# A change to a kernel

A Trainium2 kernel in raw Bass. Each change is traced through the code before it is run; then its result is given, and at the end why.

## The inputs

From the reference program:

~~~python
D_MODEL = 1024
BATCH = 1
SEQ = 128
DEPTH = 2
DEC_BATCH = 1
DEC_SEQ = 128
PAST_LEN = 128
GRID_W = 64
A_HEADS = 8
A_KV_HEADS = 2
A_HEAD_DIM = 64
A_WINDOW = 128
A_BLOCK = 128
ROPE_BASE = 10000.0
B_HEADS = 4
B_HEAD_DIM = 64
B_DECAY_RANK = 64
B_AAA_RANK = 64
B_GATE_RANK = 128
B_GN_EPS = 64e-5
C_HEADS = 4
C_KEY_DIM = 32
C_VAL_DIM = 64
C_GATE_RANK = 16
C_GATE_NORM = 16.0
C_CHUNK = 64
D_FF = 2816
N_EXPERTS = 8
TOP_K = 2
D_FF_EXPERT = 3584
LN_EPS = 1e-5
DN_ALPHA = (2.0 * DEPTH) ** 0.25
DN_BETA = (8.0 * DEPTH) ** -0.25
A_Q_W = A_HEADS * A_HEAD_DIM
A_KV_W = A_KV_HEADS * A_HEAD_DIM
B_W = B_HEADS * B_HEAD_DIM
C_K_W = C_HEADS * C_KEY_DIM
C_V_W = C_HEADS * C_VAL_DIM
IN_SPLITS = (A_Q_W, A_KV_W, A_KV_W, B_W, B_W, B_W, C_K_W, C_K_W, C_V_W, C_V_W, D_MODEL, D_MODEL, D_MODEL)
IN_W = sum(IN_SPLITS)
NEG_INF = -1e30
F32 = jnp.float32
kernel_name = "hybrid_prefix_swa_rwkv7_gla_diffusion_step"
~~~

The reference program's inputs, by name, type and shape:

~~~text
x_prompt: float32 [1, 128, 1024]
x_sample: float32 [1, 128, 1024]
cache_attn_k: float32 [1, 2, 128, 2, 64]
cache_attn_v: float32 [1, 2, 128, 2, 64]
state_rwkv: float32 [1, 2, 2, 4, 64, 64]
state_gla: float32 [1, 2, 2, 4, 32, 64]
c: float32 [1, 1024]
c_ctx: float32 [1024]
w_ada: float32 [2, 1024, 6144]
b_ada: float32 [2, 6144]
w_in: float32 [2, 1024, 5376]
attn_sink: float32 [2, 8]
rwkv_w0: float32 [2, 2, 256]
rwkv_w_a: float32 [2, 2, 1024, 64]
rwkv_w_b: float32 [2, 2, 64, 256]
rwkv_a0: float32 [2, 2, 256]
rwkv_a_a: float32 [2, 2, 1024, 64]
rwkv_a_b: float32 [2, 2, 64, 256]
rwkv_g_a: float32 [2, 1024, 128]
rwkv_g_b: float32 [2, 128, 256]
rwkv_k_k: float32 [2, 256]
rwkv_k_a: float32 [2, 256]
rwkv_r_k: float32 [2, 4, 64]
rwkv_ln_g: float32 [2, 256]
rwkv_ln_b: float32 [2, 256]
gla_gate_a: float32 [2, 2, 1024, 16]
gla_gate_b: float32 [2, 2, 16, 128]
gla_gate_bias: float32 [2, 2, 128]
gla_norm_g: float32 [2, 64]
w_up_a: float32 [2, 512, 1024]
w_up_b: float32 [2, 256, 1024]
w_up_c: float32 [2, 256, 1024]
w_out: float32 [2, 1024, 1024]
ln1_g: float32 [2, 1024]
ln1_b: float32 [2, 1024]
ln2_g: float32 [2, 1024]
ln2_b: float32 [2, 1024]
ffn_w_gate: float32 [1, 1024, 2816]
ffn_w_up: float32 [1, 1024, 2816]
ffn_w_down: float32 [1, 2816, 1024]
moe_router: float32 [1, 1024, 8]
moe_w_gate: float32 [1, 8, 1024, 3584]
moe_w_up: float32 [1, 8, 1024, 3584]
moe_w_down: float32 [1, 8, 3584, 1024]
~~~

## The kernel

This version passes the check below. Parts that the changes do not touch are left out, as marked.

~~~python
from contextlib import ExitStack
import numpy as np
import concourse.bass as bass
from concourse import mybir
ALU = mybir.AluOpType
ACT = mybir.ActivationFunctionType
AX = mybir.AxisListType
F32 = mybir.dt.float32
U32 = mybir.dt.uint32
P = 128
D = 1024
KC = D // P
TOK = 2 * P
L = 2
TW = 256
RING = 6
FF = 2816
FFE = 3584
NE = 8
# ... lines 20 to 26 stand in the diff
LEVELS = 6
SMALL = ["decay_rate", "gate_gla"]
# ... lines 29 to 37 stand in the diff
    row, col = t[:, None], t[None, :]
    parts = []
    def add(name, a):
        CST[name] = (sum(x.shape[1] for x in parts), a.shape[1])
        parts.append(a.astype(np.float32))
    add("ident", row == col)
    add("ones", np.ones((P, P)))
    add("mean_d", np.full((P, P), 1.0 / D))
    add("blk", row // 64 == col // 64)
    add("blkm", (row // 64 == col // 64) / 64.0)
# ... lines 48 to 50 left out
    for d, (inc, exc, cen) in enumerate([(le, lt, first), (ge, gt, second)]):
        add(f"tri{d}", np.concatenate([inc * 1.0 - cen, exc * 1.0 - cen], 1) * decay)
        add(f"trig{d}", (inc * 1.0 - cen) / 16.0)
        add(f"cen{d}", cen * decay)
        add(f"ceng{d}", cen / 16.0)
        add(f"mask{d}", np.concatenate([exc, exc, inc, inc], 1))
        pair = (row // 2 == col // 2) & (row != col)
        add(f"lv0T{d}", -1.0 * (exc & pair))
        add(f"lv0{d}", -1.0 * (exc.T & pair))
    for j in range(1, LEVELS + 1):
        add(f"lv{j}", (row // 2 ** (j + 1) == col // 2 ** (j + 1)) & (row // 2 ** j != col // 2 ** j))
# ... lines 62 to 65 left out
    add("cos", np.cos(ang))
    add("sin", np.sin(ang))
    same = row // 32 == col // 32
    add("rot", 1.0 * (same & (row + 16 == col)) - 1.0 * (same & (row == col + 16)))
    add("hm64", (t[:, None] // 64 == np.arange(2)[None]))
    add("hm32", (t[:, None] // 32 == np.arange(4)[None]))
    add("iota8", np.broadcast_to(np.arange(8), (P, 8)))
    return np.concatenate(parts, 1)
NCST = build_constants().shape[1]
def build_program(nc, ins, outs):
    ctx = ExitStack()
    with ctx:
        def sb(name, shape, dt=F32):
            return ctx.enter_context(nc.sbuf_tensor(name, shape, dt))
        used_names = {}
        def sem(name):
            if name not in used_names:
                used_names[name] = ctx.enter_context(nc.semaphore(name))
            return used_names[name]
        ring = sb("ring", [P, RING, KC * TW])
        cst = sb("cst", [P, NCST])
        xT = sb("xT", [P, KC, TOK])
        hT = sb("hT", [P, KC, TOK])
        cT = sb("cT", [P, KC, 2])
        cS = sb("cS", [P, KC, 2])
        bada = sb("bada", [P, L, 48])
        mod = sb("mod", [P, L, 48, 2])
        lnp = sb("lnp", [P, L, 4, KC])
        rv = sb("rv", [P, L, 15])
        omk = sb("omk", [P, L, 2])
        w0row = sb("w0row", [1, L, 512])
        glbrow = sb("glbrow", [1, L, 256])
        sinkB = sb("sinkB", [P, L, 8])
# ... lines 99 to 106 left out
        router = sb("router", [P, KC, NE])
# ... lines 108 to 119 left out
        cv = sb("cv", [P, 2, 256])
        ogs = sb("ogs", [P, 2, TOK])
        oaT = sb("oaT", [P, 4, TOK])
        obT = sb("obT", [P, 2, TOK])
        ocT = sb("ocT", [P, 2, TOK])
# ... lines 125 to 136 stand in the diff
        def shaped(v, shape):
            names = "abcd"[:len(shape)]
            if len(shape) < 2:
                return v
            return v.rearrange(f"p ({' '.join(names)}) -> p {' '.join(names)}",
                               **{k: n for k, n in zip(names[:-1], shape[:-1])})
        def carver(area, size, start=0):
            at = [start]
            def cut(*shape):
                a, n = at[0], int(np.prod(shape))
                assert a + n <= size, (a, n, size)
                at[0] = a + n
                return shaped(area[:, a:a + n], shape)
            return cut
        def bk(i, *shape):
            return shaped(bank[i][:, 0:int(np.prod(shape))], shape)
# ... lines 153 to 160 left out
        gT, bonT, Vn, yT, rtmp, rtmp2 = (cut(2, TOK) for _ in range(6))
        Bc, KcR = [cut(2, P) for _ in range(2)], [cut(2, P) for _ in range(2)]
        cut = carver(wide, WIDE)
        KR = [cut(2, 2, 2, P) for _ in range(2)]
        MTQ = [cut(2, 2, 2, P) for _ in range(2)]
        AKQ = [cut(2, 2, 2, P) for _ in range(2)]
        shared = 1024 * 6
        Tm, TmT = [cut(4, P) for _ in range(2)], [cut(4, P) for _ in range(2)]
        Xs, nU = [cut(256) for _ in range(2)], [cut(256) for _ in range(2)]
# ... lines 170 to 172 left out
        Ep, En = [cut(2, 2, P) for _ in range(2)], [cut(2, P) for _ in range(2)]
# ... lines 174 to 183 left out
        merged, mtmp, yLN, rstd = cut(KC, TOK), cut(KC, TOK), cut(KC, TOK), cut(TOK)
        cut = carver(work, WORK)
        hid, sgt = [cut(2, TOK) for _ in range(2)], [cut(2, TOK) for _ in range(2)]
# ... lines 187 to 191 left out
        def w_tile(l, name):
            w_in = ins["w_in"][l].rearrange("(c p) n -> p c n", p=P)
            if name == "decay_rate":
                return [((slice(None), 64 * d + 128 * a, 64), ins[w][l, d].rearrange("(c p) n -> p c n", p=P))
                        for a, w in enumerate(["rwkv_w_a", "rwkv_a_a"]) for d in range(2)]
# ... lines 197 to 204 left out
            t = PROJ.index(name) - len(SMALL)
            return [((slice(None), 0, TW), w_in[:, :, t * TW:(t + 1) * TW])]
        def slot8(s):
            return ring[:, s, :].rearrange("p (c n) -> p c n", c=KC)
        def slot2(s):
            return ring[:, s, :].rearrange("p (c n) -> p c n", c=2)
# ... lines 211 to 221 stand in the diff
        evac_at, n = {}, {"act": 0, "dve": 0}
        for name in PROJ:
            n[EVAC[name]] += 1
            evac_at[name] = (EVAC[name], n[EVAC[name]])
        EV_ACT, EV_DVE = n["act"], n["dve"]
        def evacuated(eng, l, name):
            who, k = evac_at[name]
            eng.wait_ge(sem(f"ev_{who}"), (EV_ACT if who == "act" else EV_DVE) * l + k)
        def dense_loop(eng, unit):
            for par in range(2):
                unit(0, par, par, par, True)
            with eng.Fori(1, DENSE_UNITS // 2) as i:
# ... lines 234 to 236 left out
        def moe_loop(eng, unit):
            for par in range(2):
                unit(0, par, par, par, True)
            with eng.Fori(1, EXPERT_UNITS // 2) as i:
                for par in range(2):
                    unit(0, i * 2 + par, i * 2 + par, par)
            with eng.Fori(1, NE) as e:
                with eng.Fori(0, EXPERT_UNITS // 2) as i:
# ... lines 245 to 247 left out
        def _(sp):
            for name, dst in [("cT", cT), ("cst", cst), ("xT", xT), ("bada", bada), ("lnp", lnp), ("rv", rv),
                              ("w0row", w0row), ("glbrow", glbrow), ("sinkB", sinkB), ("router", router)]:
                sp.dma_start(dst[:], ins[name]).then_inc(sem("params_in"), 16)
            def layer_params(l):
                if l > 0:
                    sp.wait_ge(sem("gla_out"), l)
                for name, dst in [("wbB", wbB), ("abB", abB), ("gbw", gbw), ("glb", glb), ("s0r", s0r),
                                  ("s0g", s0g), ("kcT", kcT), ("vc", vc)]:
# ... lines 257 to 285 stand in the diff
                        j0 = 2 * int(name[-1])
                        wa = ins["w_up_a"][l].rearrange("(g j d) n -> g d j n", g=2, j=4)
                        for g in range(2):
                            sp.dma_start(slot2(s)[64 * g:64 * g + 64], wa[g, :, j0:j0 + 2, :]).then_inc(full, 16)
                    else:
                        if name in ("up_b", "up_c"):
                            w = ins["w_" + name][l]
                        else:
                            w = ins["w_out"][l][int(name[-1]) * 256:int(name[-1]) * 256 + 256, :]
                        sp.dma_start(slot2(s), w.rearrange("(c p) n -> p c n", p=P)).then_inc(full, 16)
            def unit_loads(kind, u, par, gate, up, down):
# ... lines 297 to 304 stand in the diff
            mixer_tiles(0)
            dg = ins["ffn_w_gate"][0].rearrange("(c p) n -> p c n", p=P)
            du = ins["ffn_w_up"][0].rearrange("(c p) n -> p c n", p=P)
            dd = ins["ffn_w_down"][0].rearrange("(u c p) n -> p u c n", p=P, c=2)
            def dense_unit(e, r, u, par, first=False):
                cols = bass.ds(u * TW, TW)
                unit_loads("dense", None if first else u, par, dg[:, :, cols], du[:, :, cols],
                           dd[:, bass.ds(u, 1)].rearrange("p u c n -> p (u c) n"))
            dense_loop(sp, dense_unit)
# ... lines 314 to 318 left out
            def moe_unit(e, r, u, par, first=False):
                cols = bass.ds(r * TW, TW)
                unit_loads("moe", None if first else u, par,
                           mg[:, bass.ds(e, 1), :, cols].rearrange("p e c n -> p (e c) n"),
                           mu[:, bass.ds(e, 1), :, cols].rearrange("p e c n -> p (e c) n"),
                           md[:, bass.ds(u, 1)].rearrange("p u c n -> p (u c) n"))
            moe_loop(sp, moe_unit)
            sp.wait_ge(sem("y_ready"), 1)
            sp.dma_start(outs["yT"], xT[:]).then_inc(sem("stored"), 16)
            sp.wait_ge(sem("stored"), 16)
        @block.gpsimd
        def _(pool):
            for l in range(L):
                evacuated(pool, l, "kv")
# ... lines 333 to 346 left out
        def _(pe):
            mm = nc.tensor.matmul
            ident = C("ident")
            def acc(out, pairs, **kw):
                for n, (a, b) in enumerate(pairs):
# ... lines 352 to 365 stand in the diff
                for name in names:
# ... lines 367 to 372 stand in the diff
                    w = slot8(s)
                    if name == "kv":
                        acc(b[:, 0, :], [(w[:, c, 0:P], hT[:, c, :]) for c in range(KC)])
                        for st in range(2):
                            last = acc(bank[i % 2][:, 256 + P * st:384 + P * st],
                                       [(hT[:, c, P * st:P * st + P], w[:, c, P:2 * P]) for c in range(KC)])
                    elif name == "cv":
                        for st in range(2):
                            last = acc(b[:, st, :], [(hT[:, c, P * st:P * st + P], w[:, c, :]) for c in range(KC)])
                    elif name == "gate_gla":
                        acc(b[:, 0, :], [(w[:, c, 0:P], hT[:, c, :]) for c in range(KC)])
                        last = acc(b[0:32, 1, :], [(w[:, c, P:P + 32], hT[:, c, :]) for c in range(KC)])
                    else:
                        for h in range(2):
                            last = acc(b[:, h, :], [(w[:, c, P * h:P * h + P], hT[:, c, :]) for c in range(KC)])
                    last.then_inc(sem("tile_used"), 1)
            def attention(l):
                evacuated(pe, l, "kv")
                pe.wait_ge(sem("layer_in"), 128 * (l + 1))
                mm(bank[2][:, :], C("rot"), qT[:, :, P:TOK], start=True, stop=True)
                mm(bank[3][:, 0:P], C("rot"), kT[:, P:TOK], start=True, stop=True).then_inc(sem("rot_done"), 1)
                pe.wait_ge(sem("attn_in"), l + 1)
                for j in range(4):
                    mm(bank[4 + j][:, :], qL[:, j, :], kxL[:, :, :], start=True, stop=True)
# ... lines 397 to 400 left out
                for n in range(24):
                    src = pL[:, n // 2, P * (n % 2):P * (n % 2) + P] if n < 16 else pP[:, n - 16, :]
                    b = 4 + n // 4 if n < 16 else 2 + (n - 16) // 4
                    last = nc.tensor.transpose(bk(b, 4, P)[:, n % 4, :], src, ident)
# ... lines 405 to 418 left out
            def rwkv_inputs(l):
                pe.wait_ge(sem("attn_out"), l + 1)
                evacuated(pe, l, "gate_gla")
                evacuated(pe, l, "bv")
                for st in range(2):
                    mm(bank[2 + st][:, :], tanhT[:, P * st:P * st + P], wbB[:, :], start=True, stop=False)
                    mm(bank[2 + st][:, :], C("ones")[0:1, :], w0row[:, l, :], start=False, stop=True)
# ... lines 426 to 433 left out
                mm(bank[7][:, :], C("blk"), rtmp, start=True, stop=True).then_inc(sem("kk_norm"), 1)
                pe.wait_ge(sem("rw_act"), l + 1)
                for st in range(2):
                    for c in range(2):
                        last = nc.tensor.transpose(bk(2, 2, 2, P)[:, st, c, :], vT[:, c, P * st:P * st + P], ident)
                last.then_inc(sem("vn_done"), 1)
                pe.wait_ge(sem("bonus_in"), l + 1)
                mm(bank[3][:, :], C("blk"), rtmp2, start=True, stop=True).then_inc(sem("bonus_sum"), 1)
                pe.wait_ge(sem("bonus_out"), l + 1)
            def rwkv_stream(l, st):
                k = 2 * l + st + 1
                for d in range(2):
                    for c in range(2):
                        last = mm(bk(2 + d, 2, 256)[:, c, :], sigz[:, st, 256 * d + P * c:256 * d + P * c + P],
                                  C(f"tri{d}"), start=True, stop=True)
                if st == 1:
                    for d in range(2):
                        for c in range(2):
                            last = mm(bank[4][:, 2 * d + c:2 * d + c + 1],
                                      sigz[:, st, 256 * d + P * c:256 * d + P * c + P], C(f"cen{d}"),
# ... lines 454 to 456 left out
                for d in range(2):
# ... lines 458 to 460 left out
                    for c in range(2):
                        mm(bank[2 + c][:, :], Bc[d][:, c, :], KR[d][:, c, :, :, :], start=True, stop=True)
                        mm(bank[4 + c][:, :], KcR[d][:, c, :], KR[d][:, c, :, :, :], start=True, stop=True)
# ... lines 464 to 468 left out
                for j in range(1, LEVELS + 1):
                    n = (k - 1) * LEVELS + j
                    for d in range(2):
                        if j == 1:
                            pe.wait_ge(sem("mats_read"), 2 * k)
                        else:
                            pe.wait_ge(sem(f"inv_T{d}"), n - 1)
                        for h in range(4):
# ... lines 477 to 490 stand in the diff
                        c, i = h // 2, h % 2
                        out = bank[2 + d][:, 64 * h:64 * h + 64]
                        pairs = [(AKQ[d][:, c, 0, i, :], Vn[:, st, 64 * h:64 * h + 64])]
                        if st == 1:
                            pairs.append((KR[d][:, c, 0, i, :], s0c[:, 2 * d + c, :]))
                        last = acc(out, pairs)
                    last.then_inc(sem("x_done"), 1)
                for d in range(2):
                    pe.wait_ge(sem("xs_ready"), 2 * (k - 1) + d + 1)
                    for h in range(4):
                        last = mm(bank[4 + d][:, 64 * h:64 * h + 64], TmT[d][:, h, :], Xs[d][:, 64 * h:64 * h + 64],
# ... lines 502 to 504 left out
                for c in range(2):
                    for i in range(2):
# ... lines 507 to 513 left out
                        last = acc(bk(6, 2, P)[64 * i:64 * i + 64, c, :], pairs)
                last.then_inc(sem("y_done"), 1)
                if st == 0:
                    pe.wait_ge(sem("k2_ready"), l + 1)
                    for x in range(2):
                        for e in range(4):
                            last = nc.tensor.transpose(bk(2 + x, 4, P)[:, e, :], K2T[:, x, e, :], ident)
                    last.then_inc(sem("k2T_done"), 1)
                    pe.wait_ge(sem("k2n_ready"), l + 1)
                    for d in range(2):
                        for c in range(2):
                            last = acc(bk(7, 4, P)[:, 2 * d + c, :],
# ... lines 526 to 530 left out
            def rwkv_norm(l):
                mm(bank[2][:, :], C("blkm"), yT[:, :, :], start=True, stop=True).then_inc(sem("gn_mean"), 1)
                pe.wait_ge(sem("gn_sq"), l + 1)
                mm(bank[3][:, :], C("blkm"), rtmp, start=True, stop=True).then_inc(sem("gn_var"), 1)
            def gla(l):
                pe.wait_ge(sem("rwkv_out"), l + 1)
                evacuated(pe, l, "cog")
                for st in range(2):
                    mm(bk(2, 2, 256)[:, st, :], glaT[:, P * st:P * st + P], glb[:, :], start=True, stop=False)
                    last = mm(bk(2, 2, 256)[:, st, :], C("ones")[0:1, :], glbrow[:, l, :], start=False, stop=True)
# ... lines 541 to 543 left out
                for st in range(2):
                    for d in range(2):
                        mm(bk(3, 4, P)[:, 2 * st + d, :], lgv[:, st, d, :], C(f"trig{d}"), start=True, stop=True)
                for d in range(2):
                    last = mm(bank[4][:, d:d + 1], lgv[:, 1, d, :], C(f"ceng{d}"), start=True, stop=True)
                last.then_inc(sem("gcum_done"), 1)
                pe.wait_ge(sem("gq_ready"), l + 1)
                for x in range(4):
                    last = mm(bank[4 + x][:, :], KcG[:, x, :], Qx[:, x, :, :], start=True, stop=True)
# ... lines 553 to 572 left out
                mm(bank[5][:, :], C("blkm"), gsq, start=True, stop=True).then_inc(sem("gms_done"), 1)
            def rows_outer(l, tiles, src, first_bank):
                n = 0
                for name in tiles:
                    s, full = fills[(l, name)]
                    pe.wait_ge(sem(f"mix_full{s}"), full)
# ... lines 579 to 584 left out
                    last.then_inc(sem("tile_used"), 1)
# ... lines 586 to 595 left out
            def layer_norm(n):
                pe.wait_ge(sem("ln_y"), n + 1)
                acc(bank[0][:, 0:TOK], [(C("mean_d"), yLN[:, m, :]) for m in range(KC)]).then_inc(sem("ln_mean"), 1)
                pe.wait_ge(sem("ln_sq"), n + 1)
                acc(bank[1][:, 0:TOK], [(C("mean_d"), mtmp[:, m, :]) for m in range(KC)]).then_inc(sem("ln_var"), 1)
            def gate_up(kind, par, k):
                pe.wait_ge(sem(f"{kind}_full{3 * par}"), k * 16)
# ... lines 603 to 605 left out
                pe.wait_ge(sem(f"{kind}_full{3 * par + 1}"), k * 16)
# ... lines 607 to 609 left out
                last.then_inc(sem(f"{kind}_gu_used"), 1)
            def down(kind, par, k, hid_count):
                pe.wait_ge(sem(f"{kind}_full{3 * par + 2}"), k * 16)
                pe.wait_ge(sem(f"{kind}_hid"), hid_count)
                for c in range(2):
                    for m in range(KC):
                        last = mm(bk(4 + m // 2, 2, TOK)[:, m % 2, :], slot2(3 * par + 2)[:, c, P * m:P * m + P],
                                  hid[par][:, c, :], start=False, stop=False, skip_group_check=True)
                last.then_inc(sem(f"{kind}_d_used"), 1)
            def channel_mixer(l):
                pe.wait_ge(sem("h_ready"), 2 * l + 2)
                kind, units = ("dense", DENSE_UNITS) if l == 0 else ("moe", MOE_UNITS)
                if l == 1:
                    for st in range(2):
                        last = acc(bank[st][:, 0:NE], [(hT[:, c, P * st:P * st + P], router[:, c, :])
                                                       for c in range(KC)])
                    last.then_inc(sem("logits_done"), 1)
                    pe.wait_ge(sem("diag_ready"), 1)
                    for st in range(2):
                        for q in range(2):
                            last = mm(bank[4 + 2 * st + q][:, :], C("ones"), diag[:, st, 4 * q:4 * q + 4, :],
# ... lines 631 to 633 left out
                for b in range(4):
                    mm(bank[4 + b][:, :], zeros[:, 0:P], zeros[:, :], start=True, stop=False,
                       skip_group_check=True)
                gate_up(kind, 0, 1)
                def turn(i):
                    for par in (1, 0):
                        if par == 0 or not isinstance(i, int):
                            pe.wait_ge(sem(f"{kind}_hid"), i * 2 + (0 if par else 1))
                        gate_up(kind, par, i + (1 if par else 2))
                        down(kind, 1 - par, i + 1, i * 2 + (1 if par else 2))
                turn(0)
                with pe.Fori(1, (units - 1) // 2) as i:
                    turn(i)
                if units % 2 == 0:
                    pe.wait_ge(sem(f"{kind}_hid"), units - 2)
                    gate_up(kind, 1, units // 2)
                    down(kind, 0, units // 2, units - 1)
                    down(kind, 1, units // 2, units)
                else:
                    down(kind, 0, (units + 1) // 2, units)
            for l in range(L):
                project(l, FIRST)
# ... lines 656 to 661 left out
                project(l, GATES)
# ... lines 663 to 667 left out
        def _(act):
            af = nc.scalar.activation
            steps = [0]
            def chained(ins):
                steps[0] += 1
                ins.then_inc(sem("act_chain"), 1)
# ... lines 674 to 679 stand in the diff
                act.wait_ge(sem("root_in"), roots[0])
                af(buf, buf, ACT.Sqrt).then_inc(sem("root_out"), 1)
            def project(l, names):
                for name in names:
                    if EVAC[name] != "act" and name != "cog":
                        continue
                    act.wait_ge(sem("tile_used"), tile_number(l, name))
                    b = bk(PROJ.index(name) % 2, 2, TOK)
                    done = sem("ev_act")
                    if name == "decay_rate":
                        af(tanhT[:], b[:, 0, :], ACT.Tanh)
                        af(aaT[:], b[:, 1, :], ACT.Copy).then_inc(done, 1)
                    elif name == "gate_gla":
                        af(sgaT[:], b[:, 0, :], ACT.Sigmoid)
                        af(glaT[:], b[0:32, 1, :], ACT.Copy).then_inc(done, 1)
                    elif name == "cog":
                        af(ogs[:], b, ACT.Sigmoid).then_inc(sem("sig_og"), 1)
                    elif name in GATES:
                        i = GATES.index(name)
                        af(sg[:, 2 * i:2 * i + 2, :], b, ACT.Sigmoid).then_inc(done, 1)
                    else:
                        dst = {"br": rT, "bv": vT, "cv": cv}[name]
                        af(dst[:], b, ACT.Copy).then_inc(done, 1)
            def attention(l):
                act.wait_ge(sem("max_ready"), l + 1)
                for h in range(8):
                    j, g = h // 2, h % 2
                    af(pP[:, h, :], bk(2 + j // 2, 4, P)[:, 2 * (j % 2) + g, :], ACT.Exp, bias=mneg[:, h:h + 1],
                       scale=0.125, accum_out=den[:, h:h + 1])
                    af(pL[:, h, :], bk(4 + j, 2, 256)[:, g, :], ACT.Exp, bias=mneg[:, 8 + h:9 + h],
                       scale=0.125, accum_out=den[:, 8 + h:9 + h])
                af(esink, esink, ACT.Exp).then_inc(sem("probs_exp"), 1)
                act.wait_ge(sem("probsT_done"), l + 1)
                for b, n in [(7, 12), (2, 16), (3, 20)]:
                    last = af(pT[:, n:n + 4, :], bk(b, 4, P), ACT.Copy)
                last.then_inc(sem("probsT_act"), 1)
            def rwkv(l):
                act.wait_ge(sem("rw_logits"), l + 1)
                for st in range(2):
                    af(sigz[:, st, :], bank[2 + st][:, :], ACT.Sigmoid)
                for d in range(2):
                    for c in range(2):
                        af(aT[:, d, c, :], bk(4 + d, 2, TOK)[:, c, :], ACT.Sigmoid,
                           bias=rv[:, l, 2 * d + c:2 * d + c + 1])
                af(gT, bk(6, 2, TOK), ACT.Copy).then_inc(sem("rw_act"), 1)
                square_root(rtmp2)
                for st in range(2):
                    k = 2 * l + st + 1
                    act.wait_ge(sem("cum_done"), k)
                    if st == 1:
                        af(ecr, bank[4][:, 0:4], ACT.Exp).then_inc(sem("center_ready"), 1)
                    for d in range(2):
# ... lines 732 to 737 stand in the diff
                    for d in range(2):
                        act.wait_ge(sem("u_done"), 2 * (k - 1) + d + 1)
                        af(nU[d], bank[4 + d][:, 0:256], ACT.Copy, scale=-1.0).then_inc(sem("nu_ready"), 1)
                    act.wait_ge(sem("y_done"), k)
                    af(yT[:, :, P * st:P * st + P], bk(6, 2, P), ACT.Copy).then_inc(sem("yT_ready"), 1)
                square_root(rtmp2)
            def gla(l):
                act.wait_ge(sem("gabs_ready"), l + 1)
                chained(af(glog, glog, ACT.Exp))
                af(glog, glog, ACT.Ln, bias=1.0).then_inc(sem("gln_ready"), 1)
                act.wait_ge(sem("gcum_done"), l + 1)
                af(ecg, bank[4][:, 0:2], ACT.Exp)
                af(EG, bk(3, 4, P), ACT.Exp)
                af(EGn, bk(3, 4, P), ACT.Exp, scale=-1.0).then_inc(sem("gdecay_ready"), 1)
            def unit_sigmoid(kind):
                def unit(e, r, u, par, first=False):
                    act.wait_ge(sem(f"{kind}_gu_used"), u + 1)
                    if not first:
                        act.wait_ge(sem(f"{kind}_hid"), u - 1)
                    af(sgt[par], bk(2 * par, 2, TOK), ACT.Sigmoid).then_inc(sem(f"{kind}_sig"), 1)
                return unit
            for l in range(L):
                project(l, FIRST)
# ... lines 761 to 764 left out
                project(l, GATES)
# ... lines 766 to 768 left out
                else:
                    act.wait_ge(sem("gap_ready"), 1)
                    af(small[:, 0:2], small[:, 0:2], ACT.Exp).then_inc(sem("gap_exp"), 1)
                    moe_loop(act, unit_sigmoid("moe"))
                square_root(rstd)
        @block.vector
        def _(dve):
            v = nc.vector
            steps = [0]
            def chained(ins):
                steps[0] += 1
                ins.then_inc(sem("dve_chain"), 1)
                dve.wait_ge(sem("dve_chain"), steps[0])
            mul = lambda o, a, b: v.tensor_tensor(o, a, b, ALU.mult)
            add = lambda o, a, b: v.tensor_tensor(o, a, b, ALU.add)
            sub = lambda o, a, b: v.tensor_tensor(o, a, b, ALU.subtract)
            def scaled(o, a, s1, s2=None):
                return v.tensor_scalar(o, a, s1, s2, ALU.mult, ALU.add) if s2 is not None else \
                    v.tensor_scalar(o, a, s1, None, ALU.mult)
            def over(a, n, axis=1):
                x = a.unsqueeze(axis)
                shape = list(x.shape)
                shape[axis] = n
                return x.to_broadcast(shape)
            roots = [0]
            def inverse_root(buf, source, eps):
                roots[0] += 1
                v.tensor_scalar(buf, source, eps, None, ALU.add).then_inc(sem("root_in"), 1)
                dve.wait_ge(sem("root_out"), roots[0])
                chained(v.reciprocal(buf, buf))
            dve.wait_ge(sem("params_in"), 10 * 16)
            v.memset(zeros[:], 0.0)
            for l in range(L):
# ... lines 802 to 813 stand in the diff
                        sh, sc = mod[:, l, 24 * sub_layer + m, st:st + 1], mod[:, l, 24 * sub_layer + 8 + m, st:st + 1]
                        last = scaled(hT[:, m, P * st:P * st + P], xT[:, m, P * st:P * st + P], sc, sh)
                last.then_inc(sem("h_ready"), 1)
            def project(l):
                for name in FIRST:
                    if EVAC[name] != "dve":
                        continue
                    dve.wait_ge(sem("tile_used"), tile_number(l, name))
                    i = PROJ.index(name) % 2
# ... lines 823 to 826 left out
                    elif name == "kv":
# ... lines 828 to 831 left out
                    elif name == "bk":
                        last = v.tensor_copy(kfT[:], b)
                    elif name == "cqk":
# ... lines 835 to 841 left out
            def attention(l):
                dve.wait_ge(sem("rot_done"), l + 1)
                dve.wait_ge(sem("layer_in"), 128 * (l + 1))
                mul(atmp, bk(2, 4, P), over(C("sin"), 4))
                mul(qL, qT[:, :, P:TOK], over(C("cos"), 4))
                mul(krot, bank[3][:, 0:P], C("sin"))
                chained(mul(rtmp_k, kT[:, P:TOK], C("cos")))
                add(qL, qL, atmp)
                chained(add(krot, krot, rtmp_k))
                hm = C("hm64")
# ... lines 852 to 866 left out
                for st in range(2):
                    last = sub(esink[:, 8 * st:8 * st + 8], sinkB[:, l, :], mneg[:, 8 * st:8 * st + 8])
# ... lines 869 to 871 left out
                chained(add(den, den, esink))
                chained(v.reciprocal(den, den))
                mul(pP, pP, over(den[:, 0:8], P, 2))
                mul(pL, pL, over(den[:, 8:16], 256, 2)).then_inc(sem("probs_ready"), 1)
# ... lines 876 to 882 left out
            def rwkv_inputs(l):
# ... lines 884 to 901 left out
                chained(add(rtmp2, ktT[:, 0], ktT[:, 1]))
# ... lines 903 to 910 left out
            def rwkv_stream(l, st):
                k = 2 * l + st + 1
                cols = slice(P * st, P * st + P)
                hm = C("hm64")
# ... lines 915 to 929 left out
                for d in range(2):
                    dve.wait_ge(sem("mats_done"), 2 * (k - 1) + d + 1)
                    mask = C(f"mask{d}").rearrange("p (x i t) -> p x i t", x=2, i=2)
                    for c in range(2):
                        mul(MTQ[d][:, c], bk(2 + c, 2, 2, P), mask)
                    mul(Tm[d], bk(6, 4, P), over(C(f"lv0{d}"), 4))
# ... lines 936 to 938 left out
                    for c in range(2):
                        mul(TmT[d][:, 2 * c:2 * c + 2, :], MTQ[d][:, c, 0], over(C(f"lv0T{d}"), 2))
                    chained(add(Tm[d], Tm[d], over(C("ident"), 4)))
                    add(TmT[d], TmT[d], over(C("ident"), 4)).then_inc(sem("mats_read"), 1)
                for j in range(1, LEVELS + 1):
                    n = (k - 1) * LEVELS + j
                    for d in range(2):
                        dve.wait_ge(sem(f"inv_MT{d}"), n)
# ... lines 947 to 953 stand in the diff
                    for d in range(2):
                        for c in range(2):
                            e = 2 * d + c
                            scaled(K2T[:, 0, e, :], KcR[d][:, c, :], elast[:, e:e + 1])
                            last = scaled(K2T[:, 1, e, :], Bc[d][:, c, :], elast[:, e:e + 1])
# ... lines 959 to 964 left out
            def rwkv_norm(l):
                dve.wait_ge(sem("gn_mean"), l + 1)
                chained(sub(yT, yT, bk(2, 2, TOK)))
# ... lines 968 to 974 left out
                chained(add(yT, yT, bonT))
                mul(obT[:], yT, gT).then_inc(sem("rwkv_out"), 1)
            def gla(l):
                dve.wait_ge(sem("gl_done"), l + 1)
                v.tensor_scalar(gtm, bank[2][:, :], 0.0, None, ALU.min)
                chained(v.tensor_scalar(glog, bank[2][:, :], 0.0, None, ALU.max))
                sub(glog, gtm, glog).then_inc(sem("gabs_ready"), 1)
                dve.wait_ge(sem("gln_ready"), l + 1)
                sub(glog, gtm, glog).then_inc(sem("glog_ready"), 1)
                dve.wait_ge(sem("gdecay_ready"), l + 1)
                for st in range(2):
                    for d in range(2):
# ... lines 987 to 991 left out
                        for h in range(4):
                            last = scaled(Qx[:, x, h, :], Qh, C("hm32")[:, h:h + 1])
# ... lines 994 to 1000 left out
                for x in range(4):
                    last = mul(attT[:, x], bk(4 + x, 4, P), over(C(f"mask{x % 2}")[:, 256:384], 4))
                last.then_inc(sem("att_ready"), 1)
                dve.wait_ge(sem("go_done"), l + 1)
                chained(v.tensor_copy(oc, bank[2][:, :]))
# ... lines 1006 to 1011 left out
                inverse_root(gtm, bank[5][:, :], LN_EPS)
                chained(mul(oc, oc, gtm))
                v.scalar_tensor_tensor(ocT[:], shaped(oc, (2, TOK)), rv[:, l, 14:15], ogs[:], ALU.mult, ALU.mult)\
                    .then_inc(sem("gla_out"), 1)
            def merge(l):
                evacuated(dve, l, "gate11")
                for br, tile in enumerate(["up_a1", "up_b", "up_c"]):
                    dve.wait_ge(sem("tile_used"), tile_number(l, tile))
# ... lines 1020 to 1053 left out
            def unit_hidden(kind):
                def unit(e, r, u, par, first=False):
                    dve.wait_ge(sem(f"{kind}_sig"), u + 1)
                    if not first:
                        dve.wait_ge(sem(f"{kind}_d_used"), u - 1)
                    hop(kind, u, mul(sgt[par], sgt[par], bk(2 * par, 2, TOK)), 0)
                    ins = mul(hid[par], sgt[par], bk(2 * par + 1, 2, TOK))
                    if kind == "moe":
                        hop(kind, u, ins, 1)
                        gate = gateB[:, bass.ds(e, 1), :].to_broadcast([P, 2, TOK])
                        ins = mul(hid[par], hid[par], gate)
                    ins.then_inc(sem(f"{kind}_hid"), 1)
                return unit
            def hop(kind, u, ins, k):
                per = 2 if kind == "moe" else 1
                ins.then_inc(sem(f"{kind}_step"), 1)
                dve.wait_ge(sem(f"{kind}_step"), u * per + (k + 1))
            def route():
                dve.wait_ge(sem("logits_done"), 1)
                for st in range(2):
                    last = v.tensor_copy(lg[:, st, :], bank[st][:, 0:NE])
# ... lines 1075 to 1082 left out
                sub(small[:, 0:2], top8[:, :, 1], top8[:, :, 0]).then_inc(sem("gap_ready"), 1)
                dve.wait_ge(sem("gap_exp"), 1)
                chained(v.tensor_scalar(small[:, 2:4], small[:, 0:2], 1.0, None, ALU.add))
                chained(v.reciprocal(small[:, 2:4], small[:, 2:4]))
                chained(mul(small[:, 0:2], small[:, 0:2], small[:, 2:4]))
                for st in range(2):
                    v.tensor_scalar(gts[:, st, :], C("iota8"), idxf[:, st, 0:1], small[:, 2 + st:3 + st],
                                    ALU.is_equal, ALU.mult)
                    last = v.tensor_scalar(top8[:, st, :], C("iota8"), idxf[:, st, 1:2], small[:, st:st + 1],
                                           ALU.is_equal, ALU.mult)
                chained(last)
                chained(add(gts, gts, top8))
                for st in range(2):
                    for e in range(NE):
                        last = scaled(diag[:, st, e, :], C("ident"), gts[:, st, e:e + 1])
# ... lines 1098 to 1103 left out
                last.then_inc(sem("gateB_ready"), 1)
            for l in range(L):
                modulate(l, 0)
                project(l)
                attention(l)
# ... lines 1109 to 1114 stand in the diff
                layer_norm(2 * l, "tile_used", tile_number(l, "out3"))
                modulate(l, 1)
                dve.wait_ge(sem("h_ready"), 2 * l + 2)
                v.tensor_scalar(xT[:], xT[:], ALPHA, None, ALU.mult)
                if l == 0:
                    dense_loop(dve, unit_hidden("dense"))
                    layer_norm(1, "dense_d_used", DENSE_UNITS)
                else:
                    route()
                    moe_loop(dve, unit_hidden("moe"))
                    layer_norm(3, "moe_d_used", MOE_UNITS, last_norm=True)
def lay_out(x):
# ... lines 1127 to 1135 left out
    g["bada"] = chunks(x["b_ada"])
    g["lnp"] = chunks(np.stack([x["ln1_g"], x["ln1_b"], x["ln2_g"], x["ln2_b"]], 1))
    rows = [chunks(x["rwkv_a0"]).reshape(P, L, 4)]
    for n in ["rwkv_k_k", "rwkv_k_a"]:
        rows.append(chunks(x[n]))
    rows.append(chunks(x["rwkv_r_k"].reshape(L, 256)))
# ... lines 1142 to 1145 left out
    g["w0row"] = np.ascontiguousarray(x["rwkv_w0"].reshape(1, L, 512))
    g["glbrow"] = np.ascontiguousarray(x["gla_gate_bias"].reshape(1, L, 256))
    sink = x["attn_sink"].reshape(L, 2, 4).transpose(0, 2, 1).reshape(1, L, 8)
    g["sinkB"] = np.ascontiguousarray(np.broadcast_to(sink, (P, L, 8)))
    def on_diagonal(a):
        _, nd, r, n = a.shape
        out = np.zeros((nd * r, L, nd * n), a.dtype)
# ... lines 1153 to 1159 left out
    s = x["state_rwkv"][0].reshape(L, 2, 2, 2, 64, 64)
    g["s0r"] = np.ascontiguousarray(s.transpose(3, 5, 0, 1, 2, 4)).reshape(P, L, 4, 64)
    g["s0g"] = np.ascontiguousarray(x["state_gla"][0].transpose(2, 3, 0, 1, 4)).reshape(P, L, 2, 64)
    g["kcT"] = np.ascontiguousarray(x["cache_attn_k"][0].transpose(2, 3, 0, 1)).reshape(P, L, P)
    g["vc"] = np.ascontiguousarray(x["cache_attn_v"][0].transpose(1, 0, 2, 3)).reshape(P, L, P)
    g["router"] = np.ascontiguousarray(x["moe_router"][0].reshape(KC, P, NE).transpose(1, 0, 2))
# ... lines 1166 to 1170 left out
OUTS = {"yT": (P, KC, TOK), "kT": (L, P, P), "v": (L, P, P), "rwkv": (1, L, 2, 4, 64, 64), "gla": (1, L, 2, 4, 32, 64)}
# ... lines 1172 to 1187 left out
~~~

## The check

Each version is built for the chip and then run in the instruction-level simulator with its race detector on. The run must end, and the outputs must be finite and agree with the reference within bounds. A version can fail by a data race, a semaphore race, a deadlock, NaN or inf, wrong values, a read of memory that it has not written, or a refusal by the build. The simulator fills memory that was never written with NaN and refuses most reads of bytes that still belong to an earlier tile.

## Change 1, to the kernel above

~~~diff
--- before.py
+++ after.py
@@ -20,7 +20,6 @@
 DENSE_UNITS = FF // TW
 EXPERT_UNITS = FFE // TW
 MOE_UNITS = NE * EXPERT_UNITS
-ADA_TILES = 6 * D // TW
 LN_EPS = 1e-5
 GN_EPS = 64e-5
 ALPHA = (2.0 * L) ** 0.25
@@ -29,9 +28,14 @@
 FIRST = SMALL + ["q0", "q1", "kv", "br", "bk", "bv", "cqk", "cv", "cog"]
 GATES = [f"gate{i}" for i in range(12)]
 PROJ = FIRST + GATES
-MIX = PROJ + ["up_a0", "up_a1", "up_b", "up_c"] + [f"out{i}" for i in range(4)]
+ADA_TILES = 6 * D // TW
+ADA_FIRST = ADA_TILES // 2
+EARLY = [f"ada{n}" for n in range(ADA_FIRST, L * ADA_TILES)]
+MIX = [FIRST + EARLY * (l == 0) + GATES + ["up_a0", "up_a1", "up_b", "up_c"] + [f"out{i}" for i in range(4)]
+       for l in range(L)]
 MIX_DMAS = {"q0": 4, "q1": 4, "decay_rate": 4, "gate_gla": 3, "up_a0": 2, "up_a1": 2}
-MIX_TILES = len(MIX)
+MIX_TILES = [len(m) for m in MIX]
+MIX_BASE = [0, MIX_TILES[0], sum(MIX_TILES)]
 CST = {}
 def build_constants():
     t = np.arange(P)
@@ -125,12 +129,15 @@
         WORK, WIDE = 8832, 9600
         work = sb("work", [P, WORK])
         wide = sb("wide", [P, WIDE])
+        rowbuf = sb("rowbuf", [2, 2, TW])
         small = sb("small", [P, 64])
         zeros = sb("zeros", [P, 512])
         idxu = sb("idxu", [P, 2, 8], U32)
         fstate = sb("fstate", [P, 2, 2, P])
         gstate = sb("gstate", [P, 2, 256])
         bank = [ctx.enter_context(nc.psum_tensor(f"bank{i}", [P, 512], F32)) for i in range(8)]
+        def ada_rows(t, n):
+            return t[32 * (n % 2):32 * (n % 2) + 2, 0:TW]
         def C(name):
             a, n = CST[name]
             return cst[:, a:a + n]
@@ -211,11 +218,11 @@
         fills = {}
         count = [0] * RING
         for l in range(L):
-            for i, n in enumerate(MIX):
+            for i, n in enumerate(MIX[l]):
                 count[i % RING] += 16 * MIX_DMAS.get(n, 1)
                 fills[(l, n)] = (i % RING, count[i % RING])
         def tile_number(l, name):
-            return MIX_TILES * l + MIX.index(name) + 1
+            return MIX_BASE[l] + MIX[l].index(name) + 1
         EVAC = {"decay_rate": "act", "gate_gla": "act", "q0": "dve", "q1": "dve", "kv": "dve", "br": "act",
                 "bk": "dve", "bv": "act", "cqk": "dve", "cv": "act", "cog": "dve"}
         EVAC.update({g: "act" for g in GATES})
@@ -257,29 +264,26 @@
                     sp.dma_start(dst[:], ins[name][:, l]).then_inc(sem("layer_in"), 16)
             layer_params(0)
             ada = ins["w_ada"].rearrange("l (c p) n -> p l c n", p=P)
-            turns = ADA_TILES // RING
-            def ada_tile(l, i, s):
-                sp.dma_start(slot8(s), ada[:, l, :, bass.ds(i * (RING * TW) + s * TW, TW)])\
-                    .then_inc(sem(f"ada_full{s}"), 16)
-            for s in range(RING):
-                ada_tile(0, 0, s)
-            for l in range(L):
-                with sp.Fori(1 - l, turns) as i:
-                    for s in range(RING):
-                        sp.wait_ge(sem("ada_used"), i * RING + (l * ADA_TILES + s + 1 - RING))
-                        ada_tile(l, i, s)
+            for n in range(ADA_FIRST):
+                if n >= RING:
+                    sp.wait_ge(sem("ada_used"), n + 1 - RING)
+                sp.dma_start(slot8(n % RING), ada[:, 0, :, n * TW:(n + 1) * TW]).then_inc(sem(f"ada_full{n % RING}"), 16)
             def mixer_tiles(l):
-                for i, name in enumerate(MIX):
+                for i, name in enumerate(MIX[l]):
                     s = i % RING
                     if i >= RING:
-                        sp.wait_ge(sem("tile_used"), l * MIX_TILES + i - RING + 1)
+                        sp.wait_ge(sem("tile_used"), MIX_BASE[l] + i - RING + 1)
                     elif l == 0:
-                        sp.wait_ge(sem("ada_used"), L * ADA_TILES - RING + s + 1)
+                        sp.wait_ge(sem("ada_used"), ADA_FIRST - RING + s + 1)
                     else:
                         sp.wait_ge(sem("dense_gu_used" if s % 3 < 2 else "dense_d_used"),
                                    DENSE_UNITS if s < 3 else DENSE_UNITS - 1)
                     full = sem(f"mix_full{s}")
-                    if name in PROJ:
+                    if name in EARLY:
+                        n = int(name[3:])
+                        sp.dma_start(slot8(s), ada[:, n // ADA_TILES, :, (n % ADA_TILES) * TW:(n % ADA_TILES + 1) * TW])\
+                            .then_inc(full, 16)
+                    elif name in PROJ:
                         for (_, c0, cn), src in w_tile(l, name):
                             sp.dma_start(slot8(s)[:, :, c0:c0 + cn], src).then_inc(full, 16)
                     elif name.startswith("up_a"):
@@ -297,8 +301,9 @@
                 for k, src in enumerate([gate, up, down]):
                     s = 3 * par + k
                     if u is None:
-                        last = max(i for i in range(MIX_TILES) if i % RING == s)
-                        sp.wait_ge(sem("tile_used"), (MIX_TILES if kind == "moe" else 0) + last + 1)
+                        l = int(kind == "moe")
+                        last = max(i for i in range(MIX_TILES[l]) if i % RING == s)
+                        sp.wait_ge(sem("tile_used"), MIX_BASE[l] + last + 1)
                     elif k != 1:
                         sp.wait_ge(sem(f"{kind}_{'gu' if k == 0 else 'd'}_used"), u - 1)
                     sp.dma_start(slot8(s) if k < 2 else slot2(s), src).then_inc(sem(f"{kind}_full{s}"), 16)
@@ -352,14 +357,38 @@
                     last = mm(out, a, b, start=(n == 0), stop=(n == len(pairs) - 1), **kw)
                 return last
             pe.wait_ge(sem("silu_c"), 1)
-            for l in range(L):
-                with pe.Fori(0, ADA_TILES // RING) as i:
-                    for s in range(RING):
-                        pe.wait_ge(sem(f"ada_full{s}"), i * 16 + 16 + l * 16 * (ADA_TILES // RING))
-                        for h in range(2):
-                            out = bank[l][:, bass.ds(i * (4 * RING) + (4 * s + 2 * h), 2)]
-                            last = acc(out, [(slot8(s)[:, c, P * h:P * h + P], cS[:, c, :]) for c in range(KC)])
-                        last.then_inc(sem("ada_used"), 1)
+            def ada_tile(n, s, full, used):
+                pe.wait_ge(full[0], full[1])
+                if n >= 2:
+                    pe.wait_ge(sem("ada_row"), n - 1)
+                acc(ada_rows(bank[0], n), [(cS[:, c, :], slot8(s)[:, c, :])
+                                           for c in range(KC)]).then_inc(used, 1)
+            def ada_turn(n):
+                pe.wait_ge(sem("ada_row"), n + 1)
+                for h in range(2):
+                    c = 4 * (n if n < ADA_FIRST else n - ADA_FIRST) + 2 * h
+                    last = nc.tensor.transpose(bank[1][:, c:c + 2], rowbuf[:, n % 2, P * h:P * h + P],
+                                               C("ident")[0:2, 0:2])
+                last.then_inc(sem("ada_turned"), 1)
+            for n in range(ADA_FIRST):
+                ada_tile(n, n % RING, (sem(f"ada_full{n % RING}"), 16 * (n // RING + 1)), sem("ada_used"))
+                if n >= 1:
+                    ada_turn(n - 1)
+            ada_turn(ADA_FIRST - 1)
+            early = [ADA_FIRST]
+            def early_tiles(count):
+                for _ in range(count):
+                    n = early[0]
+                    early[0] += 1
+                    if n == ADA_FIRST:
+                        evacuated(pe, 0, "cv")
+                        evacuated(pe, 0, "cog")
+                    s, full = fills[(0, f"ada{n}")]
+                    ada_tile(n, s, (sem(f"mix_full{s}"), full), sem("tile_used"))
+                    if n > ADA_FIRST:
+                        ada_turn(n - 1)
+                    if n == L * ADA_TILES - 1:
+                        ada_turn(n)
             def project(l, names):
                 if names is FIRST:
                     pe.wait_ge(sem("h_ready"), 2 * l + 1)
@@ -367,6 +396,10 @@
                     i = PROJ.index(name)
                     s, full = fills[(l, name)]
                     b = bk(i % 2, 2, TOK)
+                    if l == 0 and i < 2:
+                        pe.wait_ge(sem("mod_read"), 1)
+                    if l == 0 and name == "gate0":
+                        pe.wait_ge(sem("mod_read"), 2)
                     if i >= 2:
                         evacuated(pe, l, PROJ[i - 2])
                     pe.wait_ge(sem(f"mix_full{s}"), full)
@@ -477,14 +510,18 @@
                             last = mm(bk(2 + 3 * d, 4, P)[:, h, :], MTQ[d][:, h // 2, 0, h % 2, :], Tm[d][:, h, :],
                                       start=True, stop=True)
                         last.then_inc(sem(f"inv_MT{d}"), 1)
+                    if l == 0:
+                        early_tiles(1)
                     for d in range(2):
                         pe.wait_ge(sem(f"inv_P{d}"), n)
-                        for h in range(4):
+                        for h in range(4 if j < LEVELS else 0):
                             mm(bk(3 + 3 * d, 4, P)[:, h, :], TmT[d][:, h, :], P1[d][:, h, :], start=True, stop=True)
                         for h in range(4):
                             last = mm(bk(4 + 3 * d, 4, P)[:, h, :], P1[d][:, h, :],
                                       TmT[d][:, h, :], start=True, stop=True)
                         last.then_inc(sem(f"inv_TP{d}"), 1)
+                    if l == 0:
+                        early_tiles(2)
                 for d in range(2):
                     pe.wait_ge(sem(f"inv_T{d}"), k * LEVELS)
                     for h in range(4):
@@ -674,6 +711,14 @@
                 act.wait_ge(sem("act_chain"), steps[0])
             act.wait_ge(sem("params_in"), 10 * 16)
             af(cS[:], cT[:], ACT.Sigmoid).then_inc(sem("sig_c"), 1)
+            def ada_row(n):
+                act.wait_ge(sem("ada_used") if n < ADA_FIRST else sem("tile_used"),
+                            n + 1 if n < ADA_FIRST else tile_number(0, f"ada{n}"))
+                af(rowbuf[:, n % 2, :], ada_rows(bank[0], n), ACT.Copy)\
+                    .then_inc(sem("ada_row"), 1)
+            for n in range(ADA_FIRST):
+                ada_row(n)
+            early = [ADA_FIRST]
             roots = [0]
             def square_root(buf):
                 roots[0] += 1
@@ -732,6 +777,10 @@
                         b = bk(2 + d, 2, 2, P)
                         af(Ep[d], b, ACT.Exp)
                         af(En[d], b[:, :, 0, :], ACT.Exp, scale=-1.0).then_inc(sem("decays_ready"), 1)
+                    if l == 0:
+                        for n in range(early[0], early[0] + 3 * LEVELS):
+                            ada_row(n)
+                        early[0] += 3 * LEVELS
                     for d in range(2):
                         act.wait_ge(sem("x_done"), 2 * (k - 1) + d + 1)
                         af(Xs[d], bank[2 + d][:, 0:256], ACT.Copy).then_inc(sem("xs_ready"), 1)
@@ -802,12 +851,15 @@
                 v.tensor_scalar(omk[:, l, :], rv[:, l, 6:8], -1.0, 1.0, ALU.mult, ALU.add)
             dve.wait_ge(sem("sig_c"), 1)
             mul(cS[:], cS[:], cT[:]).then_inc(sem("silu_c"), 1)
-            for l in range(L):
-                dve.wait_ge(sem("ada_used"), ADA_TILES * (l + 1))
-                chained(add(mod[:, l], bk(l, 48, 2), over(bada[:, l, :], 2, 2)))
+            def take_modulations(l, c0, c1, at):
+                chained(add(mod[:, l, c0:c1, :], shaped(bank[1][:, at:at + 2 * (c1 - c0)], (c1 - c0, 2)),
+                            over(bada[:, l, c0:c1], 2, 2)))
                 for a in (8, 32):
-                    last = v.tensor_scalar(mod[:, l, a:a + 8, :], mod[:, l, a:a + 8, :], 1.0, None, ALU.add)
-                chained(last)
+                    if c0 <= a < c1:
+                        chained(v.tensor_scalar(mod[:, l, a:a + 8, :], mod[:, l, a:a + 8, :], 1.0, None, ALU.add))
+            dve.wait_ge(sem("ada_turned"), ADA_FIRST)
+            take_modulations(0, 0, 24, 0)
+            v.memset(zeros[:, 0:1], 0.0).then_inc(sem("mod_read"), 1)
             def modulate(l, sub_layer):
                 for m in range(KC):
                     for st in range(2):
@@ -947,7 +999,8 @@
                         mul(P1[d], bk(2 + 3 * d, 4, P), over(C(f"lv{j}"), 4)).then_inc(sem(f"inv_P{d}"), 1)
                     for d in range(2):
                         dve.wait_ge(sem(f"inv_TP{d}"), n)
-                        sub(Tm[d], Tm[d], bk(3 + 3 * d, 4, P))
+                        if j < LEVELS:
+                            sub(Tm[d], Tm[d], bk(3 + 3 * d, 4, P))
                         sub(TmT[d], TmT[d], bk(4 + 3 * d, 4, P)).then_inc(sem(f"inv_T{d}"), 1)
                 if st == 0:
                     dve.wait_ge(sem("x_done"), 2 * k)
@@ -1109,6 +1162,11 @@
                 rwkv_inputs(l)
                 for st in range(2):
                     rwkv_stream(l, st)
+                if l == 0:
+                    dve.wait_ge(sem("ada_turned"), L * ADA_TILES)
+                    take_modulations(0, 24, 48, 0)
+                    take_modulations(1, 0, 48, 48)
+                    v.memset(zeros[:, 0:1], 0.0).then_inc(sem("mod_read"), 1)
                 rwkv_norm(l)
                 gla(l)
                 merge(l)
~~~

### Trace

1. Hunks in order.
- Constants: `ADA_FIRST`=12, `EARLY`=ada12..ada47, per-layer `MIX`, `MIX_TILES`, `MIX_BASE`.
- New `rowbuf` [2,2,256] and `ada_rows` on PSUM partitions 0-1 or 32-33.
- `fills` and `tile_number` use the new lists.
- SP: 12 loads up front, and early tiles join the mixer ring.
- `unit_loads`: new last-use index.
- PE: swapped ada matmul into bank 0, transposes into bank 1, `early_tiles`.
- PE `project`: waits on `mod_read`.
- PE inversion: calls to `early_tiles`; the last level drops the Tm product.
- ACT: `ada_row` up front and 18 per stream.
- DVE: `take_modulations`, a dropped Tm subtraction, and a second take after the streams.

2. Counts. `ADA_TILES` = 6144/256 = 24. `EARLY` has 48-12 = 36 names. `MIX[0]` has 11+36+12+4+4 = 67 and `MIX[1]` has 31, so `MIX_BASE` = [0, 67, 98]. PE issues 1+2 tiles per level over 6 levels, 18 per stream and 36 over two streams. ACT runs `3 * LEVELS` = 18 rows per stream. All agree.

3. SP ring, first part. Tile 0..5 load at once. Tile 6 waits `ada_used` >= 1, and tile 11 waits >= 6. PE waits `16 * (n // RING + 1)`: 16, then 32. Mixer tile s waits `ADA_FIRST - RING + s + 1` = 7+s, the use of tile 6+s, the last tenant of slot s. No slot is overwritten early.

4. SP ring, mixer part. Tile i waits `MIX_BASE[l] + i - 5`. For ada12, i=11: slot 5, waits 6, the use of index 5. For ada47, i=46: slot 4, waits 41, the use of index 40. PE takes FIRST, early tiles, then GATES, which is the `MIX[0]` order, each ending in one `tile_used`. After 67 tiles, dense slot 0 waits for index 66 and slot 1 for index 61, giving counts 67 and 62. Layer 1 slot fills still wait on dense use. `fills` runs its per-slot counts across both layers in DMA order.

5. Operands of the ada matmul. `acc(ada_rows(bank[0], n), [(cS[:, c, :], slot8(s)[:, c, :])...` has stationary [128,2], moving [128,256], output [2,256] in fp32: 1 KiB, inside one bank, at partition 0 or 32, both legal column tile starts. The transpose takes [2,128] with a [2,2] identity and writes [128,2]. ACT reads partition 32 and writes SBUF partition 0; start and count are legal for its lanes.

6. Can PE overwrite a bank 0 row that ACT still reads? Tile n waits `ada_row` >= n-1, so rows 0..n-2 are out. For n=2 it waits 1: row 0 read. For n=47 it waits 46: row 45 read. Row n-1 may be in flight while tile n is written. These lie at partitions 0-1 against 32-33, different quadrants of one bank. The Trainium skill's page "PSUM — Partial Sum Buffer" says collisions go by bank and 32-partition quadrant, and that `first_mm` clears bits only in the quadrants written. So neither a conflict nor a lost partial sum arises.

7. Can ACT overwrite `rowbuf[:, n % 2]` before `ada_turn(n-2)` read it? PE order is tile n-1, turn n-2, tile n. ACT's row n waits for the last matmul of tile n. The TensorE page states that matmuls start and complete in program order, so that increment implies turn n-2 finished. At the seam, turn 11 is issued before tile 12; across streams, turn 29 comes after tile 30 and before tile 31. The buffer is safe, and `ada_turn(n)` waits `ada_row` >= n+1, so its bytes are written.

8. Bank 0 and 1 tenants. Decay_rate overwrites bank 0 and gate_gla bank 1: both wait `mod_read` >= 1, behind DVE's chained take, and turn 11 required all 12 rows. Before tile 12 PE waits for `cv` (index 9, bank 1) and `cog` (index 10, bank 0). ACT's sigmoid of cog precedes its attention work, and PE has already passed `attn_out`, which depends on it. The visible rwkv banks are 2..7. Gate0 (index 11, bank 1) waits `mod_read` >= 2; gate1 reuses bank 0 after turn 47 required row 48.

9. Columns. Up front c = 4n+2h, from 0 to 46, giving 48 columns for chunks 0..23. Early c = 4(n-12)+2h: n=12 gives 0, n=23 gives 44 and 46, n=24 gives 48, n=47 gives 140 and 142. DVE takes 0..47 as layer 0 chunks 24..47 and 48..143 as layer 1 chunks 0..47. The +1 at 8 is in the first take, 32 in the second, both in the third. `modulate(0, 0)` reads only chunks below 16 and the remaining ones arrive before layer norm. Later transposes may clear bits, but data stays.

10. Deadlock? Startup: ACT sigmoid, DVE product, `silu_c`, PE tile 0, ACT row 0. DVE waits `ada_turned` 12 with nothing owed to PE or ACT. In a stream ACT does its exponentials, 18 rows, then `x_done`. PE tile n needs row n-2, whose tile is already issued. The inversion itself needs only DVE, and the printed ACT stream has no other step PE needs before `x_done`. Stream 0 ends at tile 29, whose row ACT took in the same group; turn 29 waits 30, already reached. DVE then waits 48 turns, the last in stream 1 level 6. No cycle.

11. Last level. PE skips the Tm product through `range(4 if j < LEVELS else 0)`, DVE skips the matching `sub`. `last` still comes from the TmT loop. The U product uses `TmT`, and Tm is rebuilt by `mul(Tm[d], ...)` next stream, after DVE passed `inv_MT`, so no stale read shows. Bank 3 and 6 were last read at level 5, before `inv_T`. Lines 502 to 513 are left out; nothing printed reads final Tm.

12. The `zeros[:, 0:1]` memsets. Both write 0.0, DVE's chained waits in `take_modulations` stand before each of them, and PE reads `zeros` only in `channel_mixer`, after `h_ready` from the same engine. The increment comes after chained reads of bank 1, so it does order PE. `rowbuf` costs 2 KiB per partition; the total cannot be formed with lines 99 to 119 left out.

13. Weighing. No fault follows from the printed lines. The riskiest new access is ACT reading one bank 0 row while PE writes the other, closed by `32 * (n % 2)` with the wait on `n - 1`. Residual doubt lies in a coarser bank check, space, and the left-out lines. The forecast is a pass.

Verdict before the run: it passes the check (chance of passing: 84 in 100).

### Result

The version passed the check.

## Why change 1 passed

A near version failed with a data race:

~~~text
PsumBankConflict: PSUM bank conflict (core 0): PE WRITE(bank1) and the earlier PE WRITE(bank1) both use PSUM bank 1, partitions 0-31, and nothing orders them: the earlier instruction is PE instruction #18 and engine PE is only synchronized with PE instructions through #16. PSUM collision: two Tensor Engine matmuls from different row tiles (stationary operands at SBUF partitions 0 and 32, tiling mode 32x128) write the same PSUM bank quadrant (partitions 0-127 and 0-127) without ordering. The PE array runs different row tiles of one tiling mode concurrently; on trn2 this is NRT error 1004 (PSUM_COLLISION) at 4 or more fp32 columns per matmul and silently wrong sums at 1-2 columns.
[cut]
~~~

From that version to this one:

~~~diff
--- before.py
+++ after.py
@@ -130,5 +130,5 @@
         work = sb("work", [P, WORK])
         wide = sb("wide", [P, WIDE])
-        rowbuf = sb("rowbuf", [34, TW])
+        rowbuf = sb("rowbuf", [2, 2, TW])
         small = sb("small", [P, 64])
         zeros = sb("zeros", [P, 512])
@@ -368,6 +368,6 @@
                 for h in range(2):
                     c = 4 * (n if n < ADA_FIRST else n - ADA_FIRST) + 2 * h
-                    last = nc.tensor.transpose(bank[1][:, c:c + 2], ada_rows(rowbuf, n)[:, P * h:P * h + P],
-                                               C("ident")[32 * (n % 2):32 * (n % 2) + 2, 32 * (n % 2):32 * (n % 2) + 2])
+                    last = nc.tensor.transpose(bank[1][:, c:c + 2], rowbuf[:, n % 2, P * h:P * h + P],
+                                               C("ident")[0:2, 0:2])
                 last.then_inc(sem("ada_turned"), 1)
             for n in range(ADA_FIRST):
@@ -715,5 +715,5 @@
                 act.wait_ge(sem("ada_used") if n < ADA_FIRST else sem("tile_used"),
                             n + 1 if n < ADA_FIRST else tile_number(0, f"ada{n}"))
-                af(ada_rows(rowbuf, n), ada_rows(bank[0], n), ACT.Copy)\
+                af(rowbuf[:, n % 2, :], ada_rows(bank[0], n), ACT.Copy)\
                     .then_inc(sem("ada_row"), 1)
             for n in range(ADA_FIRST):
~~~

The easiest place to break was bank 1. Each `ada_turn` issues two transposes, each writing two fp32 columns across all 128 partitions, and among the first 12 tiles successive turns have no wait that covers the previous turn. The passing code reads both turns' operands from partition 0: `rowbuf[:, n % 2, P * h:P * h + P]` with `C("ident")[0:2, 0:2]`. The parity selects free-dimension bytes, so every transpose uses one row tile.

The near version put odd rows at partition 32 through `ada_rows(rowbuf, n)` and a matching identity slice. Its message names stationary operands at partitions 0 and 32 writing the same bank 1 quadrants unordered. The pair is likely turn 0's last transpose and turn 1's first. Two tiles of eight matmuls are 16 instructions, and two transposes reach #18. Turn 1 waits `ada_row` >= 2, which proves only tile 1, hence "through #16".

The rule is in the message and on the PSUM page: different row tiles of one tiling mode may not write one bank quadrant at once. The message puts 1-2 columns at silently wrong sums. That the chip corrupts these transposes is not run.

Bank 0 keeps its 0/32 split safely. There it selects output partitions, hence different quadrants, while `cS` and `slot8(s)` always span all 128 partitions.

The trace in hindsight. The forecast was right. Steps 6 and 7 closed bank 0 and `rowbuf` reuse with correct waits, and steps 2 to 4 and 9 recount correctly: 67 and 31 tiles, starting columns 0 to 142. The trace is incomplete, though: step 5 checked each transpose's shape alone, and no step asked whether successive transposes into bank 1 share a row tile, the risk that broke the near version. Step 13 named bank 0 as riskiest instead. Step 8 rested on left-out lines for `attn_out` and the cog evacuation, and steps 11 and 12 flagged theirs. The pass settles the doubt about space and, for the simulator, the one about a coarser bank check.

To carry over. When small double-buffered operands feed TensorE writes of one tiling mode into one PSUM bank quadrant, check that the two buffers start in the same 32-partition row group, or that a wait or an explicit drain orders the writes. Two output rows in different quadrants are a separate question from two operands in different row tiles.
